# A change to a kernel

A Trainium2 kernel in raw Bass. Each change is traced through the code before it is run; then its result is given, and at the end why.

## The inputs

From the reference program:

~~~python
D_MODEL = 1024
BATCH = 1
SEQ = 512
DEPTH = 1
CHUNK = 64
N_HEADS = D_MODEL // 128
HEAD_DIM = 64
ATT_W = N_HEADS * HEAD_DIM
Q_BLOCK = 128
CONV_C = D_MODEL // 2
CONV_K = 31
PEER_HEADS = 8
PEER_DK = 128
PEER_DHALF = PEER_DK // 2
N_KEYS = 128
N_EXPERTS = N_KEYS * N_KEYS
PEER_TOPK = 16
PEER_BLOCK = 128
ALPHA = (2.0 * DEPTH) ** 0.25
BETA = (8.0 * DEPTH) ** -0.25
LN_EPS = 1e-5
SPLIT_SIZES = (ATT_W, ATT_W, ATT_W, N_HEADS, CONV_C, CONV_C, D_MODEL, D_MODEL)
IN_WIDTH = int(sum(SPLIT_SIZES))
kernel_name = "hybrid_fox_conformer_peer_block"
_drawn_inputs = setup_inputs
def setup_inputs(seed: int = 0) -> dict:
    key = jax.random.key(seed)
    ks = jax.random.split(key, 24)
    f32 = jnp.float32
    nrm = lambda k, shp: jax.random.normal(k, shp, f32)
    L, D = DEPTH, D_MODEL
    return {
        "x": nrm(ks[0], (BATCH, SEQ, D)),
        "c": nrm(ks[1], (BATCH, D)),
        "w_mod": nrm(ks[2], (L, D, 6 * D)) * (0.5 * D ** -0.5),
        "b_mod": nrm(ks[3], (L, 6 * D)) * 0.02,
        "w_in": nrm(ks[4], (L, D, IN_WIDTH)) * D ** -0.5,
        "b_f": jax.random.uniform(ks[5], (L, N_HEADS), f32, 1.0, 5.0),
        "conv_w": nrm(ks[6], (L, CONV_K, CONV_C)) * CONV_K ** -0.5,
        "conv_b": nrm(ks[7], (L, CONV_C)) * 0.02,
        "conv_ln_g": 1.0 + 0.02 * nrm(ks[8], (L, CONV_C)),
        "conv_ln_b": 0.02 * nrm(ks[9], (L, CONV_C)),
        "w_attn_out": nrm(ks[10], (L, ATT_W, D)) * (ATT_W ** -0.5 * BETA),
        "w_conv_out": nrm(ks[11], (L, CONV_C, D)) * (CONV_C ** -0.5 * BETA),
        "w_out": nrm(ks[12], (L, D, D)) * (D ** -0.5 * BETA),
        "ln1_g": 1.0 + 0.02 * nrm(ks[13], (L, D)),
        "ln1_b": 0.02 * nrm(ks[14], (L, D)),
        "peer_wq": nrm(ks[15], (L, D, PEER_HEADS * PEER_DK)) * D ** -0.5,
        "peer_sub_keys": nrm(ks[16], (L, 2, N_KEYS, PEER_DHALF)) * PEER_DHALF ** -0.5,
        "peer_u": nrm(ks[17], (L, N_EXPERTS, D)) * D ** -0.5,
        "peer_v": nrm(ks[18], (L, N_EXPERTS, D)) * BETA,
        "ln2_g": 1.0 + 0.02 * nrm(ks[19], (L, D)),
        "ln2_b": 0.02 * nrm(ks[20], (L, D)),
    }
def setup_inputs(seed=0):
    import zlib
    import numpy as np
    out = dict(_drawn_inputs(seed))
    spreads = {}
    factors = {'conv_b': 3.061, 'conv_ln_g': 3.967, 'conv_ln_b': 4.261, 'ln2_g': 2.835, 'ln2_b': 2.949}
    for name, (base, spread) in spreads.items():
        noise = np.random.default_rng([zlib.crc32(name.encode()), seed]).standard_normal(out[name].shape)
        drawn = base * np.exp(spread * noise) if base else spread * noise
        out[name] = __import__('jax').numpy.asarray(drawn.astype(out[name].dtype))
    for name, factor in factors.items():
        out[name] = (out[name] * factor).astype(out[name].dtype)
    return out
~~~

## The kernel

This version passes the check below. Parts that the changes do not touch are left out, as marked.

~~~python
from contextlib import ExitStack
import concourse.bass as bass
from concourse import mybir
F32 = mybir.dt.float32
F32R = mybir.dt.float32r
I32 = mybir.dt.int32
U32 = mybir.dt.uint32
ALU = mybir.AluOpType
ACT = mybir.ActivationFunctionType
AX = mybir.AxisListType.X
P = 128
D = 1024
T = 512
KD = D // P
TT = T // P
# ... lines 16 to 22 left out
PH = 8
NK = 128
TOPK = 16
# ... lines 26 to 32 left out
RAW = 4
SPL = 3
STREAM = [("mod", 0), ("mod", 8), ("mod", 1), ("mod", 9), ("w", 0), ("mod", 2), ("w", 1), ("mod", 10), ("w", 2)]
for _m in range(3, 8):
    STREAM += [("mod", _m), ("mod", _m + 8)]
for _n in range(3, NBLK):
    STREAM.append(("w", _n))
    if G0 <= _n < G0 + 32:
        STREAM.append(("mod", _n - G0 + 16))
AT_STREAM = {e: s for s, e in enumerate(STREAM)}
RECTS = [(0, 1, 16), (1, 1, 8), (2, 2, 5), (4, 4, 3), (8, 8, 1)]
NCAND = sum(na * nb for _, na, nb in RECTS)
CH = NK
GR = 8
TD = TT - 1
TN = TD * P
TB = 32
NTB = TN // TB
TOK = 4
WIDE = 8
NBT = P // TOK
NG = CH // GR
SLOTS = PH * TOPK
RING = 8
QUAD = 32
PRE_S, PRE_L, FILL = 18, 16, 8
# ... lines 59 to 69 stand in the diff
        base = (nc.sbuf_base + 31) // 32 * 32
        def sb(name, shape, dt, kb):
            return nc.alloc_sbuf_tensor_at(name, shape, dt, offset=base + int(kb * KB))
        def sem(name):
            return ctx.enter_context(nc.semaphore(name))
        bank = [ctx.enter_context(nc.psum_tensor(f"bank{i}", [P, 512], F32)) for i in range(8)]
        act_hi = sb("act_hi", [P, KD, T], F32R, 0)
        act_lo = sb("act_lo", [P, KD, T], F32R, 16)
        raw = sb("raw", [P, RAW, D], F32, 32)
        whi = sb("whi", [P, SPL, D], F32R, 48)
        wlo = sb("wlo", [P, SPL, D], F32R, 60)
        whi0 = sb("whi0", [P, D], F32R, 141)
        wlo0 = sb("wlo0", [P, D], F32R, 145)
        xres = sb("xres", [P, TT, D], F32, 72)
        prob = sb("prob", [P, 1280], F32, 72)
        probT = sb("probT", [P, TT, T], F32, 77)
        qa = sb("qa", [DH + 2, HEADS, T], F32, 88)
        ka = sb("ka", [DH + 2, HEADS, T], F32, 104)
        att_hi = sb("att_hi", [P, AT, T], F32R, 88)
        att_lo = sb("att_lo", [P, AT, T], F32R, 96)
        cvn_hi = sb("cvn_hi", [P, CT, T], F32R, 104)
        cvn_lo = sb("cvn_lo", [P, CT, T], F32R, 112)
        vals = sb("vals", [P, TT, AW], F32, 120)
        sg = sb("sg", [P, 2, T], F32, 128)
# ... lines 94 to 113 left out
        ring = sb("ring", [P, RING, D], F32, 152)
# ... lines 115 to 121 left out
        gring = sb("gring", [P, 2, NTB, 4, TB], F32, 72)
# ... lines 123 to 126 left out
        eh = sb("eh", [P, GR, TN], F32R, 120)
        el = sb("el", [P, GR, TN], F32R, 132)
        vraw = sb("vraw", [P, VR, HALF], F32, 144)
        vhi = sb("vhi", [P, VR, HALF], F32R, 184)
        gback = sb("gback", [P, 3, 2, TN], F32, 192)
# ... lines 132 to 153 left out
        idxN = small("idxN", [P, SLOTS], I32)
        idxT = small("idxT", [P, P], I32)
        own_g = small("own_g", [P, SLOTS], F32)
        own_a = small("own_a", [P, SLOTS], F32)
        assert cur[0] <= nc.sbuf_usable_end - base, cur[0]
# ... lines 159 to 172 left out
        gates_dram = nc.dram_tensor("gates_by_key", [NTB, P, NK, TB], F32, kind="Internal").ap()
        gel_dram = nc.dram_tensor("gelu_ahead", [CH // 4, P, 4, TN], F32, kind="Internal").ap()
# ... lines 175 to 178 left out
        raw_in = [sem(f"raw_in{i}") for i in range(RAW)]
# ... lines 180 to 254 left out
        stage_out = [sem(f"stage_out{i}") for i in range(2)]
        gel_out = [sem(f"gel_out{i}") for i in range(2)]
        back_in = [sem(f"back_in{i}") for i in range(3)]
        ug_in = [sem(f"ug_in{i}") for i in range(RING)]
# ... lines 259 to 263 left out
        vg_in = [sem(f"vg_in{i}") for i in range(RING)]
        quad_mm = sem("quad_mm")
        u_in = [sem(f"u_in{i}") for i in range(RAW)]
        u_hi = sem("u_hi")
        u_lo = sem("u_lo")
        u_lo_pool = sem("u_lo_pool")
        u_mm = sem("u_mm")
        gel_r = sem("gel_r")
        w_mul = sem("w_mul")
# ... lines 273 to 278 left out
        g_in = [sem(f"g_in{i}") for i in range(2)]
# ... lines 280 to 291 left out
        def need(eng, s, value):
            if value > 0:
                eng.wait_ge(s, value)
        def v_slot(n, last):
            if last and 8 <= n < 12:
                return vhi2[:, n - 8, :], vlo2[:, n - 8, :]
            return vhi[:, n % VR, :], vlo[:, n % VR, :]
        def v_before(n, last):
            if last and n >= 8:
                return n - 8 if n >= 12 else None
            return n - VR
        def w_parts(n):
            return (whi0, wlo0) if n == 0 else (whi[:, n % SPL, :], wlo[:, n % SPL, :])
        Y_BANK = (0, 2, 6, 4)
        PV_BANK = ((2, 3, 4), (0, 1, 5))
        TILES = list(range(V0)) + list(range(C0, Y0))
        z_bank = {n: (n % 3 if n < V0 else (n - C0) % 4 if n < G0 else (n - G0) % 3) for n in TILES}
        by_dve = [n for n in TILES if n == F0 or (C0 <= n < G0 and (n - C0) % 2 == 0)]
        by_act = [n for n in TILES if n not in by_dve]
        def z_wait(pe, n):
            last = [m for m in TILES if m < n and z_bank[m] == z_bank[n]]
            if last:
                m = last[-1]
                if m in by_dve:
                    pe.wait_ge(z_dve, by_dve.index(m) + 1)
                else:
                    pe.wait_ge(z_act, by_act.index(m) + 1)
# ... lines 319 to 338 stand in the diff
            sp.dma_start(cs[:], cb.broadcast_to([P, D])).then_inc(c_in, 16)
            for s in range(RAW):
                sp.dma_start(raw[:, s, :], w_modt[STREAM[s][1]]).then_inc(raw_in[s], 16)
                sp.dma_start(xres[:, s, :], x[s * P:(s + 1) * P, :]).then_inc(x_in[s], 16)
            for dst, src in ((bmod[:], b_modc), (bf[:], b_fc), (convw[:], conv_wc), (convv[:], conv_vec)):
                sp.dma_start(dst, src).then_inc(small_in, 16)
            def stream(s):
                kind, n = STREAM[s]
                if s >= RAW:
                    sp.wait_ge(raw_free, s - RAW + 1)
                sp.dma_start(raw[:, s % RAW, :], w_modt[n] if kind == "mod" else wblk[n]).then_inc(raw_in[s % RAW], 16)
            s_f = AT_STREAM[("w", C0 + 2)]
            for s in range(RAW, s_f):
                stream(s)
            sp.wait_ge(f_ready, 1)
            for h in range(HEADS):
                sp.dma_start(qa[DH:DH + 1, h, :], frow[h:h + 1, 0, :]).then_inc(aug_in, 16)
                sp.dma_start(ka[DH + 1:DH + 2, h, :], frow[h:h + 1, 1, :]).then_inc(aug_in, 16)
            for s in range(s_f, len(STREAM)):
                stream(s)
            sp.wait_ge(const_r, 2)
            for side in range(2):
                sp.dma_start(keys[side * DH:(side + 1) * DH, side * NK:(side + 1) * NK],
                             keys_t[side]).then_inc(small_in, 16)
            def load_u(c):
                vector, pool_own = low_before(c - RAW + 1)
                need(sp, u_lo, vector)
                need(sp, u_lo_pool, pool_own)
                sp.dma_start(raw[:, c % RAW, :], u_t[c]).then_inc(u_in[c % RAW], 16)
            def load_v(g, k, half):
                n, c = half * GR + k, GR * g + k
                need(sp, v_lo, 16 * g + n - VR + 1)
                src = v_half[c, half]
                sp.dma_start(vraw[:, n % VR, :], src).then_inc(v_in[n % VR], 16)
            sp.wait_ge(raw_free, len(STREAM))
            def store_gel(m):
                sp.wait_ge(gel_r, 4 * m + 4)
                sp.dma_start(gel_dram[m], gelz[:, m % 2 * 4:m % 2 * 4 + 4, :]).then_inc(gel_out[m % 2], 16)
            for c in range(CH):
# ... lines 378 to 385 stand in the diff
            def group(g):
# ... lines 387 to 392 stand in the diff
                group(g)
            sp.wait_ge(x1_out, 16)
            sp.dma_start(xfin[:, 0:TD, :], x1_dram[1:TT].rearrange("t p d -> p t d")).then_inc(x1_in, 16)
            sp.dma_start(xfin[:, TD, :], x1_dram[0]).then_inc(x1_in, 16)
# ... lines 397 to 402 stand in the diff
            for k in range(GR):
                load_v(NG - 1, k, 1)
            for i, t in enumerate((TD, 0, 1)):
                sp.wait_ge(y_p, i + 1)
                r = (t + 1) % TT * P
                sp.dma_start(out[r:r + P, :], xfin[:, t, :]).then_inc(y_out, 16)
            for half in range(2):
                sp.wait_ge(y_r, half + 1)
                cut = slice(half * HALF, (half + 1) * HALF)
                sp.dma_start(out[TD * P:TT * P, cut], xfin[:, TD - 1, cut]).then_inc(y_out, 16)
            sp.wait_ge(y_out, 16 * (TT + 1))
        @block.gpsimd
        def _(pool):
            ch = Chain(pool, pch)
            ch.link(nc.gpsimd.memset(ident[:], 0.0))
            ch.link(nc.gpsimd.affine_select(out=ident[:], in_=ident[:], compare_op=ALU.not_equal, fill=1.0,
                                            base=0, pattern=[[-1, P]], channel_multiplier=1))
            nc.gpsimd.iota(iota[:], pattern=[[1, NK]], base=0, channel_multiplier=0,
                           allow_small_or_imprecise_dtypes=True)
            nc.gpsimd.memset(consts[:], 1.0 / CC)
            ch.link(nc.gpsimd.memset(hc[:, :, 0:TAPS - 1], 0.0))
            ch.link(nc.gpsimd.memset(qa[DH:DH + 2, :, :], 1.0))
            nc.gpsimd.memset(ka[DH:DH + 2, :, :], 1.0).then_inc(const_r, 1)
# ... lines 426 to 438 left out
                ch.link(nc.gpsimd.tensor_tensor(conv[:, i, :], conv[:, i, :], ptmp[:], ALU.add))
            pool.nop().then_inc(conv_p, 1)
            pool.wait_ge(o_mm, HEADS)
            for t in range(TT):
                pool.dma_start(xres[:, t, :], x[t * P:(t + 1) * P, :]).then_inc(x_again, 16)
            for i in range(2):
                pool.dma_start(rows1[:, 1 + i, :], rows[i:i + 1].broadcast_to([P, D])).then_inc(row_in, 16)
            pool.wait_ge(blk_mm, O0)
            nc.gpsimd.memset(keys[:], 0.0).then_inc(const_r, 1)
            def gain_bias(dst, src, rows_of, t):
                ch.link(nc.gpsimd.tensor_tensor(src[:, t, :], src[:, t, :], rows_of[:, 1, :], ALU.mult))
                return nc.gpsimd.tensor_tensor(dst[:, t, :], src[:, t, :], rows_of[:, 2, :], ALU.add)
            pool.wait_ge(row_in, 32)
            for i, t in enumerate((3, 2)):
                pool.wait_ge(xa_r, 3 + i)
                gain_bias(xres, outg, rows1, t).then_inc(x1_p, 1)
            pool.wait_ge(x1_p, 2)
            pool.wait_ge(x1_r, 2)
            pool.dma_start(x1_dram.rearrange("t p d -> p t d"), xres[:]).then_inc(x1_out, 16)
            def gather(j):
                if j == 0:
                    pool.wait_ge(sel_r, 1)
                need(pool, dot_r, j - RING + 1)
# ... lines 462 to 476 stand in the diff
            for n in range(P):
                tok = n % 4 * QUAD + n // 4
                if n < RING:
                    pool.wait_ge(dot_r, SLOTS - RING + n + 1)
                else:
                    pool.wait_ge(quad_mm, (n - RING) // 4 + 1)
                pool.indirect_dma_start(
                    out=ring[:, n % RING, :], out_offset=None, in_=v_tab,
                    in_offset=bass.IndirectOffsetOnAxis(ap=idxT[:, tok:tok + 1], axis=0)).then_inc(vg_in[n % RING], 16)
            pool.wait_ge(fin_in, 32)
            for i, t in enumerate((TD, 0, 1)):
                pool.wait_ge(xa_r, 6 + i + 1)
                nc.gpsimd.tensor_tensor(xfin[:, t, :], acc[:, t, :], rows2[:, 2, :], ALU.add).then_inc(y_p, 1)
        @block.scalar
        def _(act):
            ch = Chain(act, ach)
            def hi(n):
                s = AT_STREAM[("w", n)]
                act.wait_ge(raw_in[s % RAW], 16 * (s // RAW + 1))
                need(act, blk_mm, n - SPL + 1 if n > SPL else 0)
                nc.scalar.activation(w_parts(n)[0][:, :], raw[:, s % RAW, :], ACT.Copy).then_inc(blk_hi, 1)
            def root(done, ts=slice(0, TT)):
                act.wait_ge(var_r, done)
# ... lines 500 to 523 left out
            for n in range(G0):
# ... lines 525 to 543 left out
                elif n >= C0 and (n - C0) % 2 == 1:
                    i = (n - C0) // 2
                    act.wait_ge(blk_mm, n + 1)
                    need(act, hc_r, i - 1)
# ... lines 548 to 633 left out
            def part_u(c):
                act.wait_ge(u_in[c % RAW], 16 * (c // RAW + 1))
                need(act, u_mm, c - SPL + 1)
                nc.scalar.activation(whi[:, c % SPL, :], raw[:, c % RAW, :], ACT.Copy).then_inc(u_hi, 1)
            def gelu(c):
                m = c // 4
                act.wait_ge(u_mm, c + 1)
                if c % 4 == 0 and m > 1:
                    act.wait_ge(gel_out[m % 2], 16 * (m // 2))
                nc.scalar.activation(gelz[:, c % PS, :], bank[c % 2][:, 0:TN], ACT.Gelu_apprx_tanh).then_inc(gel_r, 1)
            def ahead(c):
                if c:
                    gelu(c - 1)
                if c + 2 < CH:
                    part_u(c + 2)
            def gates(t, b):
# ... lines 650 to 652 left out
                if t0 == 0 and blk > 1:
                    act.wait_ge(stage_out[s], 16 * (blk // 2))
                act.wait_ge(gt_mm, n + 1)
                nc.scalar.activation(stage[:, s, :, t0:t0 + TOK].rearrange("p i t -> p t i"),
                                     bank[2 + b % 2][:, :].rearrange("p (t i) -> p t i", t=TOK),
                                     ACT.Copy).then_inc(gt_sb, 1)
                if t0 == TB - TOK:
                    act.wait_ge(gt_sb, n + 1)
                    act.dma_start(gates_dram[blk], stage[:, s]).then_inc(stage_out[s], 16)
            def selecting(t, c0):
                for j in range(PRE_S):
                    ahead(c0 + j)
                    if j == 12:
                        act.wait_ge(gate_sub, t + 1)
                        nc.scalar.activation(sel[:, 1, :, :], cv[:], ACT.Exp).then_inc(gate_exp, 1)
            def laying(t, c0):
                for b in range(NBT):
                    if b % 2 == 0:
                        ahead(c0 + b // 2)
                    gates(t, b)
            part_u(0)
            part_u(1)
            selecting(0, 0)
            c0 = PRE_S
            for t in range(1, TT):
                selecting(t, c0)
                c0 += PRE_S
                if t > 1:
# ... lines 681 to 703 stand in the diff
                if before is not None:
# ... lines 705 to 718 stand in the diff
                    part_v(0, j - 5)
            gelu(CH - 1)
            def group(g, last=False):
                for k in range(GR):
                    if k == 0:
                        part_w(GR * g + GR - 1, GR - 1)
                    part_v(g, k + 3, last)
                    if g == W_GROUP and k == 0:
                        act.wait_ge(dot_r, SLOTS)
                        nc.scalar.activation(own_a[:], own_a[:], ACT.Gelu_apprx_tanh).then_inc(own_gel, 1)
                for k in range(GR):
                    if k + 11 < 16:
                        part_v(g, k + 11, last)
                    elif not last:
                        part_v(g + 1, k - 5)
                    if k and not last:
                        part_w(GR * g + GR + k - 1, k - 1)
            for k in range(4, GR - 1):
                part_w(k, k)
            for g in range(NG):
                group(g, g == NG - 1)
            for i, t in enumerate((TD, 0, 1, 2)):
                root(5 + i, slice(t, t + 1))
# ... lines 742 to 746 left out
        def _(dve):
            ch = Chain(dve, dch)
            link = ch.link
            done = [0]
            def until(n):
                while done[0] <= AT_STREAM[("w", n)]:
                    entry()
            def entry():
                s = done[0]
                kind, n = STREAM[s]
                dve.wait_ge(raw_in[s % RAW], 16 * (s // RAW + 1))
                if kind == "mod":
                    nc.vector.scalar_tensor_tensor(out=raw[:, s % RAW, :], in0=raw[:, s % RAW, :], scalar=1.0,
                                                   in1=cs[:], op0=ALU.mult, op1=ALU.mult,
                                                   accum_out=modc[:, n:n + 1]).then_inc(raw_free, 1)
                else:
                    dve.wait_ge(blk_hi, n + 1)
                    high, low = w_parts(n)
                    nc.vector.tensor_tensor(low[:, :], raw[:, s % RAW, :], high[:, :].bitcast(F32),
                                            ALU.subtract).then_inc(raw_free, 1)
                done[0] += 1
# ... lines 768 to 788 left out
            def scaled(dst, src, t):
                return nc.vector.tensor_scalar(dst[:, t, :], src[:, t, :], mv[:, t, 0:1], sq[:, 2, t:t + 1],
                                               ALU.subtract, ALU.mult)
            def centred(dst, src, rows_of, t):
                return nc.vector.scalar_tensor_tensor(out=dst[:, t, :], in0=src[:, t, :], scalar=mv[:, t, 0:1],
                                                      in1=rows_of[:, 1, :], op0=ALU.subtract, op1=ALU.mult)
# ... lines 795 to 798 left out
            def low_part(kd, before):
                dve.wait_ge(a_hi, before + kd + 1)
                nc.vector.tensor_tensor(act_lo[:, kd, :], uraw[:, kd, :], act_hi[:, kd, :].bitcast(F32),
                                        ALU.subtract).then_inc(a_lo, 1)
# ... lines 803 to 818 left out
            for kd in range(KD + 1):
                if kd < KD:
                    while done[0] <= AT_STREAM[("mod", 8 + kd)]:
                        entry()
                    dve.wait_ge(raw_free, done[0])
# ... lines 824 to 828 left out
            for n in range(G0):
# ... lines 830 to 837 left out
                elif n == V0 + 2:
                    dve.wait_ge(f_exp, 1)
                    link(nc.vector.tensor_scalar(frow[:, 2, :], frow[:, 2, :], 0.0, None, ALU.min))
                    link(nc.vector.tensor_tensor(frow[:, 2, :], frow[:, 2, :], frow[:, 3, :], ALU.subtract))
# ... lines 842 to 882 left out
            def att_part(i):
                dve.wait_ge(part_hi, i + 1)
                nc.vector.tensor_tensor(att_lo[:, i, :], attT[:, i, :], att_hi[:, i, :].bitcast(F32),
                                        ALU.subtract).then_inc(part_lo, 1)
# ... lines 887 to 922 left out
            for i in range(CT):
                nc.vector.tensor_tensor(conv[:, i, :], conv[:, i, :], bank[4][:, :], ALU.subtract).then_inc(conv_c, 1)
# ... lines 925 to 937 left out
            for i in range(CT):
                dve.wait_ge(part_hi, AT + i + 1)
                nc.vector.tensor_tensor(cvn_lo[:, i, :], conv[:, i, :], cvn_hi[:, i, :].bitcast(F32),
                                        ALU.subtract).then_inc(part_lo, 1)
# ... lines 942 to 946 left out
            for j in range(4):
# ... lines 948 to 953 left out
                for r in range(2):
                    m = 2 * j + r
                    dve.wait_ge(a_hi, KD + m + 1)
                    nc.vector.tensor_tensor(act_lo[:, m, :], ga[:, m, :], act_hi[:, m, :].bitcast(F32),
                                            ALU.subtract).then_inc(a_lo, 1)
# ... lines 959 to 1025 left out
            def low_u(c):
                if on_pool(c):
                    return
                dve.wait_ge(u_hi, c + 1)
                nc.vector.tensor_tensor(wlo[:, c % SPL, :], raw[:, c % RAW, :],
                                        whi[:, c % SPL, :].bitcast(F32), ALU.subtract).then_inc(u_lo, 1)
            def dot(j):
                dve.wait_ge(ug_in[j % RING], 16 * (j // RING + 1))
                nc.vector.scalar_tensor_tensor(out=ring[:, j % RING, :], in0=ring[:, j % RING, :], scalar=1.0,
                                               in1=x2s[:], op0=ALU.mult, op1=ALU.mult,
                                               accum_out=own_a[:, j:j + 1]).then_inc(dot_r, 1)
            dots = iter(range(SLOTS))
            def best(lists, top, idx, spare, between, free=None):
                for o, v in zip(top, lists):
                    last = nc.vector.max(o[:, 0:8], v)
                link(last)
                between()
                for o, v, i in zip(top, lists, idx):
                    nc.vector.max_index(i[:, 0:8], o[:, 0:8], v)
                between()
                for o, v, w in zip(top, lists, spare):
                    last = nc.vector.match_replace(w, o[:, 0:8], v, NEG)
                link(last)
                if free is not None:
                    nc.vector.nop().then_inc(free, 1)
                between()
                for o, w in zip(top, spare):
                    last = nc.vector.max(o[:, 8:16], w)
                link(last)
                between()
                for o, w, i in zip(top, spare, idx):
                    last = nc.vector.max_index(i[:, 8:16], o[:, 8:16], w)
                link(last)
                between()
            both = [(h, s) for h in range(PH) for s in range(2)]
            heads = range(PH)
            def select(t, c0):
                split = [0]
# ... lines 1064 to 1072 stand in the diff
                     [sv[:, h, s, :] for h, s in both], [si[:, h, s, :] for h, s in both],
                     [sc2[:, 2 * h + s, :] for h, s in both], ahead, sc_read)
                link(nc.vector.tensor_copy(sif[:], si[:]))
                link(nc.vector.tensor_scalar(sif[:, :, 0, :], sif[:, :, 0, :], float(NK), None, ALU.mult))
                for src, dst in ((sv, cand), (sif, ecand)):
                    off = 0
                    for a, na, nb in RECTS:
                        shape = [P, PH, na, nb]
                        last = nc.vector.tensor_tensor(
                            dst[:, :, off:off + na * nb].rearrange("p h (a b) -> p h a b", b=nb),
                            src[:, :, 0, a:a + na].unsqueeze(3).broadcast_to(shape),
# ... lines 1084 to 1093 stand in the diff
                                        ALU.subtract).then_inc(gate_sub, 1)
                def compare(h):
                    shape = [P, TOPK, NCAND]
                    nc.vector.tensor_tensor(eq[:, h % 2], posf[:, h, :].unsqueeze(2).broadcast_to(shape),
                                            iota[:, 0:NCAND].unsqueeze(1).broadcast_to(shape),
                                            ALU.is_equal).then_inc(eq_r, 1)
                def numbered(h):
                    dve.wait_ge(eq_r, 8 * t + (h + 1))
                    nc.vector.tensor_tensor(eq[:, h % 2], eq[:, h % 2],
                                            ecand[:, h, :].unsqueeze(1).broadcast_to([P, TOPK, NCAND]),
                                            ALU.mult).then_inc(eqm_r, 1)
                compare(0)
                compare(1)
                numbered(0)
                for h in heads:
                    ahead()
                    if h + 1 < PH:
                        numbered(h + 1)
                    dve.wait_ge(eqm_r, 8 * t + (h + 1))
                    link(nc.vector.tensor_reduce(sel[:, 0, h, :], eq[:, h % 2], AX, ALU.add))
                    if h + 2 < PH:
                        compare(h + 2)
                dve.wait_ge(gate_exp, t + 1)
                link(nc.vector.tensor_reduce(gsum[:, 0, :], sel[:, 1, :, :], AX, ALU.add))
# ... lines 1118 to 1124 left out
                while split[0] < PRE_S:
                    ahead()
# ... lines 1127 to 1138 left out
            def one_hots(t, o):
                shape = [P, WIDE, NK]
                n = P // WIDE * (t - 1) + o
                need(dve, gt_mm, 2 * n - 2)
# ... lines 1143 to 1151 left out
            def laying(t, c0):
                one_hots(t, 0)
                for o in range(P // WIDE):
                    if o + 1 < P // WIDE:
                        one_hots(t, o + 1)
                    low_u(c0 + o + 2)
                    dot(next(dots))
            low_u(0)
            low_u(1)
# ... lines 1161 to 1163 left out
            c0 = PRE_S
            for t in range(1, TT):
                select(t, c0)
                c0 += PRE_S
                if t > 1:
                    laying(t - 1, c0)
                    c0 += PRE_L
                transposed(t)
            laying(TT - 1, c0)
            def weigh(g, k):
                c = GR * g + k
                q, pr = c // 4, c // 2
                dve.wait_ge(back_in[pr % 3], 16 * (pr // 3 + 1))
                dve.wait_ge(g_in[q % 2], 16 * (q // 2 + 1))
                need(dve, v_mm, 16 * g + k - 7)
                need(dve, w_lo, c - 1)
                nc.vector.tensor_tensor(wf[:, k % 2, :].rearrange("p (b t) -> p b t", t=TB),
                                        gback[:, pr % 3, c % 2, :].rearrange("p (b t) -> p b t", t=TB),
                                        gring[:, q % 2, :, c % 4, :], ALU.mult).then_inc(w_mul, 1)
            def low_w(g, k):
                dve.wait_ge(w_hi, GR * g + k + 1)
                nc.vector.tensor_tensor(el[:, k, :], wf[:, k % 2, :], eh[:, k, :].bitcast(F32),
                                        ALU.subtract).then_inc(w_lo, 1)
            def low_v(g, n, last=False):
                dve.wait_ge(v_hi, 16 * g + n + 1)
                hi_slot, lo_slot = v_slot(n, last)
                nc.vector.tensor_tensor(lo_slot, vraw[:, n % VR, :], hi_slot.bitcast(F32),
                                        ALU.subtract).then_inc(v_lo, 1)
            def wait_sum(g, half, t):
                if t < TD - 1 or (g == NG - 1 and half == 1):
                    dve.wait_ge(pv_mm, 2 * (TD - 1) * g + (TD - 1) * half + t + 1)
                else:
                    dve.wait_ge(v_mm, 16 * g + GR * half + GR)
            def add(g, half, first):
                for t in range(TD):
                    wait_sum(g, half, t)
                    need(dve, pv_add, 2 * TD * g + TD * half + t - 2 * TD + 1)
# ... lines 1201 to 1206 left out
            def residual(t, half):
                cut = slice(half * HALF, (half + 1) * HALF)
                dve.wait_ge(pv_add, 2 * TD * (NG - 1))
# ... lines 1210 to 1217 left out
            def last_sum(t, half):
                cut = slice(half * HALF, (half + 1) * HALF)
                dve.wait_ge(pv_add, 2 * TD * (NG - 1) + TD * half + t + 1)
                link(nc.vector.tensor_tensor(xfin[:, t, cut], xfin[:, t, cut], acc[:, t, cut], ALU.add))
                return bn(xfin, t, half)
            def own_rows(half):
                cut = slice(half * HALF, (half + 1) * HALF)
                link(nc.vector.tensor_tensor(acc[:, TD, cut], bank[6 + half][:, :], rows2[:, 0, cut], ALU.mult))
                link(nc.vector.scalar_tensor_tensor(out=xfin[:, TD, cut], in0=xfin[:, TD, cut], scalar=ALPHA,
                                                    in1=acc[:, TD, cut], op0=ALU.mult, op1=ALU.add))
                return bn(xfin, TD, half)
            def group(g, first=False, last=False):
                for k in range(GR):
                    if k == 0:
                        if first is not True:
                            add(g - 1, 1, first == "second")
                            low_w(g, GR - 2)
                        weigh(g, GR - 1)
                        low_w(g, GR - 1)
                    if last and k == 0:
                        dve.wait_ge(w_mul, CH)
# ... lines 1239 to 1243 left out
                    if last and k > 2:
                        if k < 3 + TD:
# ... lines 1246 to 1249 left out
                    if g < DOT_GROUPS:
                        dot(next(dots))
# ... lines 1252 to 1254 left out
                if last:
                    for t in range(TD):
# ... lines 1257 to 1259 left out
                for k in range(GR):
# ... lines 1261 to 1264 left out
                    if k and not last:
                        weigh(g + 1, k - 1)
                        if k < GR - 1:
                            low_w(g + 1, k - 1)
                    if g == W_GROUP and k == 0:
                        for i in range(2):
                            dve.wait_ge(gel_out[i], 16 * (CH // 8))
# ... lines 1272 to 1280 left out
                if last:
                    for t in range(TD):
# ... lines 1283 to 1287 left out
                    scales(own_rows(1), 5, ts=slice(TD, TT), meanwhile=lambda: centred(acc, xfin, rows2, TD))
            for j in range(FILL):
                if CH - FILL + j + 2 < CH:
                    low_u(CH - FILL + j + 2)
                dot(next(dots))
                if j == 4:
                    for i in range(2):
                        dve.wait_ge(stage_out[i], 16 * (NTB // 2))
# ... lines 1296 to 1300 left out
            for k in range(4, GR - 1):
# ... lines 1302 to 1306 left out
            for t in range(TD):
                last_gated(t, 1)
                scales(last_sum(t, 1), 6 + t, shift=t < TD - 1, ts=slice(t, t + 1),
                       meanwhile=lambda: centred(acc, xfin, rows2, t))
            for half in range(2):
                finished(xfin, acc, rows2, TD - 1, slice(half * HALF, (half + 1) * HALF)).then_inc(y_r, 1)
        @block.tensor
        def _(pe):
# ... lines 1315 to 1336 left out
            def tile(n, o):
                low_ready(n)
                for kd in range(KD):
                    w = slice(kd * P, (kd + 1) * P)
                    last = three(o, whi[:, n % SPL, w], wlo[:, n % SPL, w], act_hi[:, kd, :], act_lo[:, kd, :],
# ... lines 1342 to 1357 left out
            def rows_block(n, b, o0, blocks=1, tile_done=None):
                for i in range(blocks):
                    low_ready(n + i)
                for t in range(TT):
                    for kk in range(2 * blocks):
                        kd = 2 * b + kk
                        s = (n + kk // 2) % SPL
                        w = slice(kk % 2 * HALF, (kk % 2 + 1) * HALF)
                        c = slice(t * P, (t + 1) * P)
                        last = three(bank[o0 + t][:, :], act_hi[:, kd, c], act_lo[:, kd, c],
                                     whi[:, s, w], wlo[:, s, w], kd == 0, kd == KD - 1)
# ... lines 1369 to 1383 left out
            def scores(h, q):
                need(pe, p_exp, 4 * h + q - 1)
# ... lines 1386 to 1388 left out
            def prob_T(h, q):
                pe.wait_ge(p_norm, 4 * h + q + 1)
                need(pe, pT_sb, 4 * h + q - 1)
# ... lines 1392 to 1395 left out
            def attend(h):
                pe.wait_ge(pT_sb, 4 * h + 4)
                need(pe, o_sb, h)
# ... lines 1399 to 1423 left out
            def branch_block(n, j, src_hi, src_lo, first):
                low_ready(n)
                for r in range(2):
                    for k in range(AT):
                        pe.wait_ge(part_lo, first + k + 1)
                        w = slice((r * AT + k) * P, (r * AT + k + 1) * P)
                        last = three(bank[Y_BANK[j] + r][:, :], whi[:, n % SPL, w], wlo[:, n % SPL, w],
# ... lines 1431 to 1482 left out
            def first_product(c, kds=range(KD)):
                if kds[0] == 0:
                    if on_pool(c):
                        pe.wait_ge(u_lo_pool, low_before(c + 1)[1])
                    else:
                        pe.wait_ge(u_lo, low_before(c + 1)[0])
                    need(pe, gel_r, c - 1)
                for kd in kds:
                    w = slice(kd * P, (kd + 1) * P)
                    last = three(bank[c % 2][:, 0:TN], whi[:, c % SPL, w], wlo[:, c % SPL, w],
# ... lines 1493 to 1495 left out
            def retrieval_scores(t):
                need(pe, sc_read, t)
# ... lines 1498 to 1501 left out
            def sel_T(t):
                pe.wait_ge(sel_r, t + 1)
                pe.wait_ge(xs_r, 2)
                need(pe, selT_sb, t)
                need(pe, gt_sb, NBT * (t - 1))
# ... lines 1507 to 1511 left out
            def token_gates(t, b):
                n = NBT * (t - 1) + b
                pe.wait_ge(one_r, n // 2 + 1)
                need(pe, gt_sb, n - 1)
# ... lines 1516 to 1523 left out
            def selecting(t, c0):
                for j in range(PRE_S):
                    first_product(c0 + j)
                    if j == PRE_S // 2 and t + 1 < TT:
                        retrieval_scores(t + 1)
            def laying(t, c0):
                for b in range(NBT):
                    token_gates(t, b)
                    first_product(c0 + b // 2, range(b % 2 * 4, b % 2 * 4 + 4))
            retrieval_scores(0)
            selecting(0, 0)
            sel_T(0)
            c0 = PRE_S
            for t in range(1, TT):
                selecting(t, c0)
                c0 += PRE_S
                if t > 1:
                    laying(t - 1, c0)
                    c0 += PRE_L
                sel_T(t)
            laying(TT - 1, c0)
            for c in range(CH - FILL, CH):
                first_product(c)
            pe.wait_ge(gt_sb, NBT * TD)
            def second_product(g, k, half):
                n = half * GR + k
                pe.wait_ge(v_lo, 16 * g + n + 1)
                pe.wait_ge(w_lo, GR * g + k + 1)
                if g == 0 and k == 0 and half == 1:
                    pe.wait_ge(gel_r, CH)
                for t in range(TD):
                    if k == 0:
                        need(pe, pv_add, 2 * TD * (g - 1) + TD * half + t + 1)
                    c = slice(t * P, (t + 1) * P)
                    last = three(bank[PV_BANK[half][t]][:, :], eh[:, k, c], el[:, k, c], vhi[:, n % VR, :], vlo[:, n % VR, :],
                                 k == 0, k == GR - 1)
                    if k == GR - 1 and t < TD - 1:
                        last.then_inc(pv_mm, 1)
                last.then_inc(v_mm, 1)
            def quad(i):
                if i == 0:
                    pe.wait_ge(wz_r, 4)
                for j in range(4):
                    n = 4 * i + j
                    pe.wait_ge(vg_in[n % RING], 16 * (n // RING + 1))
                for half in range(2):
                    for j in range(4):
                        last = mm(bank[6 + half][j * QUAD:(j + 1) * QUAD, :], wz[:, j * QUAD + i, :],
                                  ring[:, (4 * i + j) % RING, half * HALF:(half + 1) * HALF],
# ... lines 1573 to 1580 stand in the diff
                for k in range(GR):
                    second_product(g, k, 0)
                    if last and k == 2:
                        pe.wait_ge(pv_add, 2 * TD * g)
                        gate_row(dg2, 0, 2)
                    if g == W_GROUP and k == 6:
                        pe.wait_ge(own_w, 1)
                        nc.tensor.transpose(bank[6][:, 0:P], own_a[:], ident[:]).then_inc(wT_mm, 1)
                    beside(g, 0, k)
                if not last:
                    for k in range(GR):
                        second_product(g, k, 1)
                        beside(g, 1, k)
            for g in range(NG):
                group(g, g == NG - 1)
            g = NG - 1
            pe.wait_ge(g_row, 2)
            for t in range(TD):
                c = slice(t * P, (t + 1) * P)
                pe.wait_ge(pv_add, 2 * TD * (g - 1) + TD + t + 1)
                for k in range(GR):
                    if t == 0:
                        pe.wait_ge(v_lo, 16 * g + GR + k + 1)
                    h, l = v_slot(GR + k, True)
                    ins = three(bank[PV_BANK[1][t]][:, :], eh[:, k, c], el[:, k, c], h, l, k == 0, k == GR - 1)
                ins.then_inc(pv_mm, 1)
def kernel(**inputs):
# ... lines 1608 to 1627 left out
    arrays = {
# ... lines 1629 to 1637 left out
        "u_t": a["peer_u"][0].reshape(CH, P, KD, P).transpose(0, 3, 2, 1).reshape(CH, P, D),
# ... lines 1639 to 1652 left out
~~~

## The check

Each version is built for the chip and then run in the instruction-level simulator with its race detector on. The run must end, and the outputs must be finite and agree with the reference within bounds. A version can fail by a data race, a semaphore race, a deadlock, NaN or inf, wrong values, a read of memory that it has not written, or a refusal by the build. The simulator fills memory that was never written with NaN and refuses most reads of bytes that still belong to an earlier tile.

## Change 1, to the kernel above

~~~diff
--- before.py
+++ after.py
@@ -59,11 +59,13 @@
 assert TT * PRE_S + TD * PRE_L + FILL == CH
 PS = 8
 VR = 4
-DOT_S, DOT_G = 16, 8
-DOT_GROUPS = 3
+DOT_S = (0,) * 6 + (0, 0, 0, 0) + (1, 1, 1, 1, 1, 1, 1, 1)
+DOT_G = 8
+DOT_GROUPS = 6
+SEARCHING = (0, 1, 2, 3, 4, 5, 8, 9)
 W_GROUP = DOT_GROUPS
 V_GROUP = W_GROUP + 1
-assert TD * (DOT_S + PRE_L) + FILL + DOT_G * DOT_GROUPS == SLOTS
+assert len(DOT_S) == PRE_S and TD * (sum(DOT_S) + PRE_L) + FILL + DOT_G * DOT_GROUPS == SLOTS
 def build(nc, x, cb, b_modc, w_modt, wblk, b_fc, conv_wc, conv_vec, keys_t, u_t, u_tab, v_tab, rows, out):
     with ExitStack() as ctx:
         KB = 1024
@@ -319,20 +321,12 @@
         def tri(q):
             return P * q * (q + 1) // 2
         v_half = v_tab.rearrange("(c e) (h d) -> c h e d", e=P, h=2)
+        S_AT = (0, PRE_S, 2 * PRE_S, 3 * PRE_S + PRE_L)
         def on_pool(c):
-            return c > 3 and c % 3 == 2
+            return any(c - c0 - 2 in SEARCHING for c0 in S_AT)
         def low_before(c):
             theirs = sum(on_pool(i) for i in range(c))
             return c - theirs, theirs
-        def dots_beside(c):
-            n, c0 = 0, PRE_S
-            for t in range(1, TT):
-                n += min(max(0, c - c0 - 1 - (PRE_S - DOT_S)), DOT_S)
-                c0 += PRE_S
-                if t > 1:
-                    n += min(max(0, c - c0 - 2), PRE_L)
-                    c0 += PRE_L
-            return n + min(max(0, c - c0 - 2), PRE_L + FILL)
         block = ctx.enter_context(nc.Block())
         @block.sync
         def _(sp):
@@ -378,8 +372,22 @@
                 load_u(c)
                 if c % 4 == 3 and c > 3:
                     store_gel(c // 4 - 1)
+            def load_g(q):
+                need(sp, w_mul, 4 * q - 4)
+                sp.dma_start(gring[:, q % 2], gates_dram[:, :, 4 * q:4 * q + 4, :].rearrange("b p i t -> p b i t")
+                             ).then_inc(g_in[q % 2], 16)
+            def load_back(pr):
+                m = pr // 2
+                need(sp, w_mul, 2 * pr - 4)
+                sp.wait_ge(gel_out[m % 2], 16 * (m // 2 + 1))
+                sp.dma_start(gback[:, pr % 3], gel_dram[m, :, 2 * (pr % 2):2 * (pr % 2) + 2, :]
+                             ).then_inc(back_in[pr % 3], 16)
             for i in range(2):
                 sp.wait_ge(stage_out[i], 16 * (NTB // 2))
+            for i in range(3):
+                load_back(i)
+            for i in range(2):
+                load_g(i)
             for k in range(VR):
                 load_v(0, k, 0)
             store_gel(CH // 4 - 1)
@@ -387,6 +395,11 @@
                 for k in range(GR):
                     if g > 0 or k >= VR:
                         load_v(g, k, 0)
+                    pr = (GR * g + k) // 2 - 1
+                    if k % 2 == 0 and 3 <= pr + 3 < CH // 2 and pr >= 0:
+                        load_back(pr + 3)
+                    if k % 4 == 0 and pr > 0 and pr // 2 + 2 < CH // 4:
+                        load_g(pr // 2 + 2)
                 for k in range(GR):
                     load_v(g, k, 1)
             for g in range(NG - 2):
@@ -397,6 +410,11 @@
             group(NG - 2)
             for k in range(GR):
                 load_v(NG - 1, k, 0)
+                pr = (CH - GR + k) // 2 - 1
+                if k % 2 == 0 and pr + 3 < CH // 2:
+                    load_back(pr + 3)
+                if k == 0:
+                    load_g(CH // 4 - 1)
             sp.wait_ge(w_mul, CH)
             for i in range(2):
                 sp.dma_start(rows2[:, 1 + i, :], rows[2 + i:3 + i].broadcast_to([P, D])).then_inc(fin_in, 16)
@@ -462,15 +480,27 @@
                 pool.indirect_dma_start(
                     out=ring[:, j % RING, :], out_offset=None, in_=u_tab,
                     in_offset=bass.IndirectOffsetOnAxis(ap=idxN[:, j:j + 1], axis=0)).then_inc(ug_in[j % RING], 16)
+            def low_u(c):
+                pool.wait_ge(u_hi, c + 1)
+                nc.gpsimd.tensor_tensor(wlo[:, c % SPL, :], raw[:, c % RAW, :], whi[:, c % SPL, :].bitcast(F32),
+                                        ALU.subtract).then_inc(u_lo_pool, 1)
             issued = 0
-            for c in range(CH):
-                if on_pool(c):
-                    pool.wait_ge(u_hi, c + 1)
-                    nc.gpsimd.tensor_tensor(wlo[:, c % SPL, :], raw[:, c % RAW, :], whi[:, c % SPL, :].bitcast(F32),
-                                            ALU.subtract).then_inc(u_lo_pool, 1)
-                while c >= PRE_S + 4 and issued < min(SLOTS, dots_beside(c) + RING):
-                    gather(issued)
-                    issued += 1
+            done = 0
+            def selecting(t):
+                nonlocal issued, done
+                for i in range(PRE_S):
+                    if i in SEARCHING:
+                        low_u(S_AT[t] + i + 2)
+                    while t and issued < done + RING:
+                        gather(issued)
+                        issued += 1
+                    if t:
+                        done += DOT_S[i]
+            selecting(0)
+            for t in range(1, TT):
+                selecting(t)
+                if t > 1:
+                    done += PRE_L
             for j in range(issued, SLOTS):
                 gather(j)
             pool.wait_ge(selT_sb, 1)
@@ -681,23 +711,9 @@
                     laying(t - 1, c0)
                     c0 += PRE_L
             laying(TT - 1, c0)
-            def load_g(q):
-                need(act, w_mul, 4 * q - 4)
-                act.dma_start(gring[:, q % 2], gates_dram[:, :, 4 * q:4 * q + 4, :].rearrange("b p i t -> p b i t")
-                              ).then_inc(g_in[q % 2], 16)
-            def load_back(pr):
-                m = pr // 2
-                need(act, w_mul, 2 * pr - 4)
-                act.wait_ge(gel_out[m % 2], 16 * (m // 2 + 1))
-                act.dma_start(gback[:, pr % 3], gel_dram[m, :, 2 * (pr % 2):2 * (pr % 2) + 2, :]
-                              ).then_inc(back_in[pr % 3], 16)
             def part_w(c, k):
                 act.wait_ge(w_mul, c + 1)
                 nc.scalar.activation(eh[:, k, :], wf[:, k % 2, :], ACT.Copy).then_inc(w_hi, 1)
-                if c % 4 == 3 and c // 4 + 2 < CH // 4:
-                    load_g(c // 4 + 2)
-                if c % 2 == 1 and c // 2 + 3 < CH // 2:
-                    load_back(c // 2 + 3)
             def part_v(g, n, last=False):
                 act.wait_ge(v_in[n % VR], 16 * (4 * g + n // VR + 1))
                 before = v_before(n, last)
@@ -705,14 +721,11 @@
                     need(act, v_mm, 16 * g + before + 1)
                 hi_slot, _ = v_slot(n, last)
                 nc.scalar.activation(hi_slot, vraw[:, n % VR, :], ACT.Copy).then_inc(v_hi, 1)
-            for i in range(2):
-                act.wait_ge(stage_out[i], 16 * (NTB // 2))
-            for i in range(2):
-                load_g(i)
-            for i in range(3):
-                load_back(i)
             for j in range(FILL):
                 ahead(CH - FILL + j)
+                if j == 4:
+                    for i in range(2):
+                        act.wait_ge(stage_out[i], 16 * (NTB // 2))
                 if j >= 4:
                     part_w(j - 4, j - 4)
                 if j >= 5:
@@ -1064,9 +1077,9 @@
                 def ahead():
                     if split[0] < PRE_S:
                         low_u(c0 + split[0] + 2)
+                        for _ in range(DOT_S[split[0]] if t else 0):
+                            dot(next(dots))
                         split[0] += 1
-                        if t and split[0] > PRE_S - DOT_S:
-                            dot(next(dots))
                 ahead()
                 dve.wait_ge(sc_mm, t + 1)
                 best([bank[4 + h // 2][:, (h % 2) * 256 + s * NK:(h % 2) * 256 + (s + 1) * NK] for h, s in both],
@@ -1084,10 +1097,12 @@
                             src[:, :, 1, 0:nb].unsqueeze(2).broadcast_to(shape), ALU.add)
                         off += na * nb
                 link(last)
-                ahead()
+                while split[0] < 8:
+                    ahead()
                 best([cand[:, h, :] for h in heads], [cv[:, h, :] for h in heads],
                      [pos[:, h, :] for h in heads], [cand2[:, h, :] for h in heads], lambda: None)
-                ahead()
+                while split[0] < 10:
+                    ahead()
                 nc.vector.tensor_copy(posf[:], pos[:])
                 link(nc.vector.tensor_copy(gsum[:, 1, :], cv[:, :, 0]))
                 nc.vector.tensor_tensor(cv[:], cv[:], gsum[:, 1, :].unsqueeze(2).broadcast_to([P, PH, TOPK]),
@@ -1573,8 +1588,8 @@
                                   start=i == 0, stop=i == QUAD - 1)
                 last.then_inc(quad_mm, 1)
             def beside(g, half, k):
-                if k in ((3, 7), (4,))[half]:
-                    i = 3 * (g - V_GROUP) + 2 * half + k // 4 % 2 * (1 - half)
+                if k % 4 == 3:
+                    i = 4 * (g - V_GROUP) + 2 * half + k // 4
                     if 0 <= i < QUAD:
                         quad(i)
             def group(g, last=False):
~~~

### Trace

1. The diff, hunk by hunk.
 - Constants: `DOT_S` becomes an 18-entry tuple, `DOT_GROUPS` 6, `SEARCHING` eight positions, W_GROUP 6, V_GROUP 7.
 - `on_pool` uses `S_AT`; `dots_beside` is removed.
 - SP queue: `load_g` and `load_back` move here (gring, gback, g_in, back_in, gel_out, w_mul), with calls before and inside `group` and in the tail.
 - Pool: `low_u` and `gather` run under `selecting(t)`, with counters `issued` and `done` (ring, ug_in, u_lo_pool, dot_r).
 - Scalar: the two loaders go; the stage_out waits move to j == 4 of the fill loop.
 - Vector `ahead`: dots are taken by `DOT_S[split[0]]`; two `while split[0] < ...` loops are added.
 - Tensor `beside`: quads at k = 3 and 7 in both halves (banks 6 and 7).

2. Constants. sum(DOT_S) = 8 and len = 18. 3*(8+16) + 8 + 8*6 = 72 + 8 + 48 = 128 = SLOTS, so both asserts hold.

3. Who makes the low part of each c? S_AT = (0, 18, 36, 70). Vector's c0 goes select(0) at 0, select(1) at 18, select(2) at 36, laying(1) at 54, select(3) at 70, laying(2) at 88, laying(3) at 104, fill at 120. The bases match. The pool takes c = base + 2 + {0..5, 8, 9}: 2..7, 10, 11; 20..25, 28, 29; 38..43, 46, 47; 72..77, 80, 81. Pool's `selecting` issues exactly these in rising order, and vector's `low_u` returns on them. Each c has one producer, and `low_before` counts both semaphores from the same predicate. The partition closes.

4. Slot reuse for wlo and raw. The pool writes wlo[c%3] after `pool.wait_ge(u_hi, c + 1)`, and `part_u(c)` waited for `u_mm` c-2, meaning product c-3 is finished. `load_u(c)` needs `low_before(c-3)` on both semaphores, so low part c-4 is done before raw[c%4] is refilled. For c = 2 the need on u_mm is 0, so that slot's release from the w blocks rests on waits in lines left out; nothing printed shows it open.

5. Vector's dots. In `ahead`, `for _ in range(DOT_S[split[0]] if t else 0)` gives none for i = 0..9 and one each for i = 10..17. So select(1) takes dots 0..7, select(2) takes 8..15, and laying(1, 54) takes dot 16+o at trip o, after `low_u(c0 + o + 2)`, that is low part 56+o.

6. Pool's gathers. The loop body is: low_u if i is in SEARCHING, then `while t and issued < done + RING`, then `done += DOT_S[i]`.
 - t = 1: i = 0 does low_u(20), then gathers 0..7. At i = 17 done is 7, so issued reaches 15. done ends at 8.
 - t = 2: i = 0 does low_u(38), then gather 15, which needs dot_r 8; vector's dot 7 is in select(1), so that is met. At i = 17 done is 15, issued reaches 23 (gathers 0..22). done ends at 16.
 - Then `if t > 1: done += PRE_L` makes done 32, with no gather beside it.
 - t = 3: i = 0 is in SEARCHING, so low_u(S_AT[3] + 2) = low_u(72) comes first, and gather 23 stands behind it.

7. Can gather 23 wait that long? Vector's laying(1) reaches dot 23 at o = 7, after low part 63. `dve.wait_ge(ug_in[j % RING], 16 * (j // RING + 1))` with j = 23 waits on ug_in[7] ≥ 48. Gathers 7 and 15 give only 32, and only gather 23 gives the rest. Each ring slot has its own semaphore, so no other gather fills the count.

8. What low_u(72) needs: u_hi ≥ 73. u_hi rises once per part_u, in order, so part_u(72) must have run. It sits in scalar's `ahead(70)`, the first trip of selecting(3), after `gelu(69)`, which waits u_mm ≥ 70. Product 69 waits u_lo for c = 69. on_pool(69): 69-36-2 = 31 and 69-18-2 = 49 are not in SEARCHING, and base 70 gives a negative number, so it is vector's, at laying(1) o = 13. Already product 64 lacks its low part, since 64 comes at o = 8, right after the blocked dot.

9. The ring of waits: vector at dot 23 (o = 7) waits for gather 23; the pool queue waits in low_u(72) for u_hi 73; scalar needs product 69 for that; the tensor queue needs low part 64 and later from vector, behind dot 23. Is there an escape? The omitted lines belong to other functions or to other parts of these bodies; the printed pool schedule from `issued = 0` to the final gather loop is complete in the diff, and program order on a queue keeps a blocked wait ahead of what follows. SP gives no help either: load_u(72) itself needs low parts up to 68.

10. Was this avoided before? The removed loop ran over every c and its `dots_beside(c)` counted laying dots, so gathers were issued between laying low parts. In the new text the PRE_L dots are counted in one step, with no gather beside it before `low_u(72)`.

11. Remaining places, briefly. Quads: i = 4*(g-7) + 0..3, with g = 7..14 giving 0..31; the last group takes none. load_back: three up front, then pr+3 = 3 at g = 0, k = 2, onwards every second k, 63 at c = 122; its wait on w_mul 2*pr-4 frees the slot of pair pr-3 (2*pr-4 equals 2*(pr-3)+2). load_g: q = 2 is issued at c = 4 with pr = 1, needing w_mul 4, and q = 31 is issued in the tail at k = 0 with need 120. Last `gel_out` values are met by store_gel(30) and store_gel(31), issued before `group(0)`. These close, and they all come after the stalled phase.

12. Forecast: vector, pool, scalar and tensor queues should stop in laying(1) in a cycle that does not depend on timing, since it follows from program order and counts alone. No earlier race appears in the printed lines. The expected first failure is a deadlock.

Verdict before the run: it deadlocks (chance of passing: 3 in 100).

### Result

The version deadlocked.

~~~text
DeadlockException: Deadlock detected!
simulate(): machine quiescent with 21 timeline(s) still parked — deadlock:
  core 0 I-13617: parked on SemWait { wait: SyncWait { sync_type: semaphore, id: 182, ant_name: Some("one_r"), wait_mode: sem_ge_imm, wait_value: Some(10), wait_reg: None }, receive_overhead_ns: 12 }
  core 0 I-1904: parked on SemWait { wait: SyncWait { sync_type: semaphore, id: 218, ant_name: Some("u_hi"), wait_mode: sem_ge_imm, wait_value: Some(73), wait_reg: None }, receive_overhead_ns: 35 }
  core 0 I-3814: parked on SemWait { wait: SyncWait { sync_type: semaphore, id: 183, ant_name: Some("gt_mm"), wait_mode: sem_ge_imm, wait_value: Some(19), wait_reg: None }, receive_overhead_ns: 8 }
  core 0 I-610: parked on SemWait { wait: SyncWait { sync_type: semaphore, id: 222, ant_name: Some("gel_r"), wait_mode: sem_ge_imm, wait_value: Some(64), wait_reg: None }, receive_overhead_ns: 0 }
  core 0 I-7232: parked on SemWait { wait: SyncWait { sync_type: semaphore, id: 199, ant_name: Some("ug_in7"), wait_mode: sem_ge_imm, wait_value: Some(48), wait_reg: None }, receive_overhead_ns: 7 }
[cut]
~~~

## Trying a fix

Steps 6 to 10 found it: `ug_in7` 48 is vector at dot 23, `u_hi` 73 is the pool in `low_u(72)`, and `one_r` 10, `gt_mm` 19 and `gel_r` 64 follow; the list is cut. `done += PRE_L` skips laying's gathers, so they must be issued there, before `low_u(72)`.

~~~diff
--- before.py
+++ after.py
@@ -501,5 +501,9 @@
                 selecting(t)
                 if t > 1:
-                    done += PRE_L
+                    for _ in range(PRE_L):
+                        while issued < done + RING:
+                            gather(issued)
+                            issued += 1
+                        done += 1
             for j in range(issued, SLOTS):
                 gather(j)
~~~

After `selecting(2)` the pool issues gathers 23 to 38; gather 38 needs `dot_r` 31, reached inside laying(1), so `low_u(72)` follows freely. Gather 39 then needs 32, which laying(1) ends with. After `selecting(3)` no `low_u` remains. The count stays below SLOTS. The risk is a second fault in the group phase that the stall hid: the loaders moved to the sync queue and the shifted quads, whose counts close but whose buffer sharing partly rests on left-out lines. Chance of passing: 82 in 100.

The patched version passed the check.

The run confirms that vector, scalar and tensor leave laying(1), that Pool gets past `low_u(72)`, and that the group phase with the moved loaders passes; it tests no hunk alone, and the patched version was not run on a chip. The patch cures the fault and gives up no part of the change. For t = 3 it issues what the final `for j in range(issued, SLOTS)` loop would have issued next in any case, so laying(2) and laying(3) had no such gap.

## Why change 1 failed

The deciding rule comes from the code: a wait at the head of an engine's queue holds everything behind it, so what a consumer needs up to the point that a wait depends on has to be issued before that wait. The removed loop kept this by counting the laying dots in `dots_beside(c)`. A chip would hang too, since the Trainium skill ("Debugging Trainium Hangs") names unsatisfiable semaphore waits as a cause; not run there.

The trace in hindsight. The forecast was right; steps 6 to 8 decided it.

Step 9 is true as a dependency in "the tensor queue needs low part 64 and later", but the queue stops earlier, at `token_gates(1, 18)`, before product 63, whose low part was made at o = 7. Step 12 is false in "vector, pool, scalar and tensor queues should stop in laying(1)": Pool stops in `selecting(3)`, at `low_u(72)`.

Step 4 left the start of the wlo slots to left-out lines; the patched version passes with that start unchanged. It also keeps the partition of step 3 and the moved loaders of step 11.

To carry over. When one in-order queue does two kinds of work, find for each of its waits how far the consumer must come before that wait can pass, and check that every item the consumer takes up to that point is issued ahead of the wait, including in stretches where the producer has no loop of its own.
